# A change to a kernel

A Trainium2 kernel in raw Bass. Each change is traced through the code before it is run; then its result is given, and at the end why.

## The inputs

From the reference program:

~~~python
D_MODEL = 1024
BATCH = 1
SEQ = 256
DEPTH = 1
HEAD_DIM = D_MODEL // 16
N_FOX_HEADS = 8
N_MOBA_HEADS = 8
FOX_WIDTH = N_FOX_HEADS * HEAD_DIM
MOBA_WIDTH = N_MOBA_HEADS * HEAD_DIM
IN_COLS = 3 * FOX_WIDTH + N_FOX_HEADS + 3 * MOBA_WIDTH + 2 * D_MODEL
Q_BLOCK = 128
MOBA_BLOCK = 256
MOBA_TOPK = 3
MOBA_Q_CHUNK = 32
PEER_HEADS = 8
PEER_N_KEYS = 128
PEER_N_EXPERTS = PEER_N_KEYS * PEER_N_KEYS
PEER_TOPK = 16
PEER_QUERY_DIM = 256
PEER_HALF = PEER_QUERY_DIM // 2
PEER_TOKEN_CHUNK = 128
EPS = 1e-6
NEG = -1e30
kernel_name = "hybrid_fox_moba_peer_adaln_block"
_drawn_inputs = setup_inputs
def setup_inputs(seed: int = 0) -> dict:
    key = jax.random.key(seed)
    ks = jax.random.split(key, 20)
    D = D_MODEL
    nrm = lambda k, shape, s: jax.random.normal(k, shape, jnp.float32) * s
    return {
        "x": nrm(ks[0], (BATCH, SEQ, D), 1.0),
        "c": nrm(ks[1], (BATCH, D), 1.0),
        "w_ada": nrm(ks[2], (DEPTH, D, 6 * D), D ** -0.5),
        "b_ada": nrm(ks[3], (DEPTH, 6 * D), 0.02),
        "norm1_g": 1.0 + nrm(ks[4], (DEPTH, D), 0.05),
        "w_in": nrm(ks[5], (DEPTH, D, IN_COLS), D ** -0.5),
        "b_fgate": jnp.linspace(1.0, 4.0, N_FOX_HEADS, dtype=jnp.float32)[None, :] + nrm(ks[6], (DEPTH, N_FOX_HEADS), 0.1),
        "fox_q_g": 1.0 + nrm(ks[7], (DEPTH, HEAD_DIM), 0.05),
        "fox_k_g": 1.0 + nrm(ks[8], (DEPTH, HEAD_DIM), 0.05),
        "moba_q_g": 1.0 + nrm(ks[9], (DEPTH, HEAD_DIM), 0.05),
        "moba_k_g": 1.0 + nrm(ks[10], (DEPTH, HEAD_DIM), 0.05),
        "w_up_fox": nrm(ks[11], (DEPTH, FOX_WIDTH, D), FOX_WIDTH ** -0.5),
        "w_up_moba": nrm(ks[12], (DEPTH, MOBA_WIDTH, D), MOBA_WIDTH ** -0.5),
        "w_out": nrm(ks[13], (DEPTH, D, D), D ** -0.5),
        "norm2_g": 1.0 + nrm(ks[14], (DEPTH, D), 0.05),
        "w_peer_q": nrm(ks[15], (DEPTH, D, PEER_HEADS * PEER_QUERY_DIM), D ** -0.5),
        "peer_sub_keys": nrm(ks[16], (DEPTH, PEER_HEADS, 2, PEER_N_KEYS, PEER_HALF), PEER_HALF ** -0.5),
        "peer_u": nrm(ks[17], (DEPTH, PEER_N_EXPERTS, D), D ** -0.5),
        "peer_v": nrm(ks[18], (DEPTH, PEER_N_EXPERTS, D), (PEER_HEADS * PEER_TOPK) ** -0.5),
    }
def setup_inputs(seed=0):
    import zlib
    import numpy as np
    out = dict(_drawn_inputs(seed))
    spreads = {}
    factors = {'b_ada': 3.555,
     'norm1_g': 3.81,
     'fox_q_g': 8.0,
     'fox_k_g': 8.0,
     'moba_q_g': 8.0,
     'moba_k_g': 8.0,
     'norm2_g': 7.963}
    for name, (base, spread) in spreads.items():
        noise = np.random.default_rng([zlib.crc32(name.encode()), seed]).standard_normal(out[name].shape)
        drawn = base * np.exp(spread * noise) if base else spread * noise
        out[name] = jnp.asarray(drawn.astype(out[name].dtype))
    for name, factor in factors.items():
        out[name] = (out[name] * factor).astype(out[name].dtype)
    return out
~~~

## The kernel

This version passes the check below. Parts that the changes do not touch are left out, as marked.

~~~python
import math
from contextlib import ExitStack
import concourse.bass as bass
from concourse import mybir
F32 = mybir.dt.float32
F32R = mybir.dt.float32r
U32 = mybir.dt.uint32
I32 = mybir.dt.int32
ALU = mybir.AluOpType
ACT = mybir.ActivationFunctionType
AX_X = mybir.AxisListType.X
P = 128
EPS = 1e-6
NEG = -1e30
HD = 64
HEADS = 8
TOPK = 16
LISTS = 2 * HEADS
# ... lines 19 to 21 left out
NW = 4
NHI = 6
NLO = 4
ND = 8
# ... lines 26 to 28 left out
QK = (QA, KA, QB, KB)
NZ_QKV = 6
LAG = 2
HEAD_PAIRS = HEADS // 2
LOW_ROW = 32
NZ = 10
NGATE = NZ - NZ_QKV
ADA = 12
ADA_FIRST = 4
# ... lines 38 to 41 left out
ITEMS = [(t, g, p) for t in range(2) for g in range(2) for p in range(HEAD_PAIRS)]
ALL_STEPS = len(ITEMS) + LAG + 1
ADA_LATE = {3: 6, 6: 7, 10: 8, 14: 9}
GATE2 = (10, 11)
ADA_LATE_FIRST = min(ADA_LATE.values())
# ... lines 47 to 53 stand in the diff
ALONE = 4
Y_PARTS = [[slice(0, 512), slice(512, 1024)], [slice(0, 512), slice(512, 768), slice(768, 1024)]]
LAST_PART = (1, 2)
def y_parts_before(t):
    return sum(len(parts) for parts in Y_PARTS[:t])
# ... lines 59 to 69 left out
def plan_buffers():
    order, waiting = [], list(BUFFERS)
    fills, last, table = {}, {}, []
    for n in range(ROWS):
        while waiting and waiting[0][1] <= n:
            order.insert(0, waiting.pop(0)[0]) if n else order.append(waiting.pop(0)[0])
        name = order.pop(0)
        order.append(name)
        table.append((name, fills.get(name, 0), last.get(name)))
# ... lines 79 to 84 stand in the diff
    if t == 0 and m < 2:
        return [m]
    return [m - 1, m] if m % 2 == 1 else []
def z_order(tiles):
    items = []
    behind = []
    for c in range(NZ_QKV):
        items += [("z", c, t) for t in range(tiles)]
        if c - 1 in ADA_DURING:
            items.append(("ada", ADA_DURING[c - 1]))
        if c == QA:
            items.append("f")
        if c == KB:
            items.append("Fcol")
    return items
def query_items(t, m):
    return [("qp", t, m)] + [("sc", t, m)] * (len(scored(t, m)) > 0)
def psum_plan(tiles):
    items = [("xT", t, h) for t in range(tiles) for h in range(2)]
    items += z_order(tiles)
    for u in range(ALL_STEPS):
        for what, i in (("S", u), ("PT", u - LAG), ("y", u - LAG - 1)):
            if 0 <= i < len(ITEMS):
                items.append((what,) + ITEMS[i])
# ... lines 109 to 115 stand in the diff
    items += [("up", 1, 1, 0), ("up", 1, 0, 1), ("up", 1, 1, 1)]
    items += [("mixT", 1, 0), ("ada", GATE2[0]), ("mixT", 1, 1)]
    items += [("o", 1, q) for q in range(2)]
    items.append(("ada", GATE2[1]))
    later = [(SLOT["h2T1"], 0, [("h2T", 1, h) for h in range(2)])]
    for t in range(tiles):
        later += [(slot, 1, query_items(t, m)) for m, slot in enumerate(SLOT["queries"][t]) if slot is not None]
    for _, _, keys in sorted(later, key=lambda entry: entry[:2]):
        items += keys
    return {key: n for n, key in enumerate(items)}
def gate_blocks(u):
    return range(sum(GATE_STEP[:u]), sum(GATE_STEP[:u + 1]))
def block_kernel(nc, x, small, b_ada, b_fgate, norm2_g, ada_t, in_t, up_t, out_t, peer_t, keys_t, peer_uv, out):
    T, D = x.shape[1], x.shape[2]
    TILES = T // P
    KD = D // P
# ... lines 132 to 139 left out
    chunks = [("ada", n) for n in range(ADA_FIRST)]
# ... lines 141 to 143 left out
    chunk_no = {key: n for n, key in enumerate(chunks)}
    assert [chunk_no[key] % NW for key in (("up", 0), ("up", 1), ("out", 0), ("out", 1))] == [2, 3, 0, 1]
    table = plan_buffers()
    with ExitStack() as ctx:
        def sb(name, shape, dt=F32):
            return ctx.enter_context(nc.sbuf_tensor(name, shape, dt))
        def sem(name):
            return ctx.enter_context(nc.semaphore(name))
        ring = sb("ring", [P, NW, KD, 512])
        kz = sb("kz", [P, 2, HEAD_PAIRS, 2, T])
        v_sb = sb("v_sb", [P, TILES, 2, GW])
        with ExitStack() as first:
            def sb_first(name, shape):
                return first.enter_context(nc.sbuf_tensor(name, shape, F32R))
            hT_hi = sb_first("hT_hi", [P, KD, T])
            hT_lo = sb_first("hT_lo", [P, KD, T])
            w_hi = sb_first("w_hi", [P, NHI, 512])
            w_lo = sb_first("w_lo", [P, NLO, 512])
            sel = sb_first("sel", [P, HEADS, P])
        extra = sb("extra", [P, 2 * D])
        sc = sb("sc", [P, LISTS * P])
        tT = sb("tT", [P, TILES, KD, P])
        skT = sb("skT", [P, LISTS, P])
        diag = sb("diag", [P, ND, P])
        spare = sb("spare", [P, 2 * D])
        pads = diag[:, 0, 0:(KD + 1) * (2 * ADA_FIRST - 1)].rearrange("p (k c) -> p k c", k=KD + 1)
        mod_rows = diag[0:ADA_FIRST, 4:8, :].rearrange("p a n -> p (a n)")
        x_sb = sb("x_sb", [P, TILES, D])
        gates = sb("gates", [P, TILES, 4, 512])
        hT = gates[:, 0, :, :].rearrange("p a n -> p (a n)").rearrange("p (k t) -> p k t", t=T)
        h2 = gates[:, 0, :, :].rearrange("p a n -> p (a n)").rearrange("p (t d) -> p t d", t=TILES)
        rows = sb("rows", [P, 5, D])
        wide = rows[:, 3, :]
        score = sb("score", [P, NS, 2, T])
# ... lines 178 to 192 stand in the diff
        yT = sb("yT", [P, TILES, 2, 4, P])
        dist_i = yT[:, 0, 0, :, :].rearrange("p b n -> p (b n)")[:, 0:T].bitcast(I32)
        qp = sb("qp", [P, 2, 2, P])
        sm = sb("sm", [P, 140])
# ... lines 197 to 214 left out
        ss = sb("ss", [P, TILES * HEADS])
        sq4 = sb("sq4", [P, 4])
        root_of_one = sb("root_of_one", [P, 1])
        nrm = sb("nrm", [P, 4, TILES * HEADS])
# ... lines 219 to 255 left out
        halves = peer_uv.rearrange("r (a d) -> (r a) d", d=D)
# ... lines 257 to 270 left out
        s_chunk = [sem(f"chunk_landed{n}") for n in range(NW)]
        s_peer = [sem(f"query_weights_landed{n}") for n in range(4)]
        s_keys = sem("sub_keys_landed")
# ... lines 274 to 283 left out
        s_gate = sem("gate_product_ready")
# ... lines 285 to 294 left out
        s_var = sem("variance_ready")
        s_root = sem("root_ready")
# ... lines 297 to 305 left out
        s_norm2_row = sem("second_norm_factor_row_ready")
# ... lines 307 to 312 left out
        s_h_hi = sem("hT_hi_ready")
        s_h_lo = sem("hT_lo_ready")
        s_turned = sem("q_or_k_turned")
        s_turned_read = sem("q_or_k_in_sbuf")
# ... lines 317 to 322 stand in the diff
        s_warm = sem("root_of_one_ready")
        s_g0 = sem("top_scores_shifted")
        s_g1 = sem("top_scores_exp")
        s_eid = sem("expert_ids_ready")
# ... lines 327 to 339 left out
        def bank(key):
            if key in turned_no:
                n = turned_no[key] % 2
                return ps_y[:, n * 512:(n + 1) * 512]
            return banks[plan[key] % NB]
        def await_item(eng, key):
            if key in turned_no:
                eng.wait_ge(s_turned, turned_no[key] + 1)
            else:
                eng.wait_ge(s_item, plan[key] + 1)
        def read(ins, key):
            return ins.then_inc(s_turned_read if key in turned_no else s_bank[plan[key] % NB], 1)
        def await_read(eng, key):
            if key in turned_no:
                eng.wait_ge(s_turned_read, turned_no[key] + 1)
            else:
                eng.wait_ge(s_bank[plan[key] % NB], plan[key] // NB + 1)
        def await_chunk_read(eng, n):
# ... lines 358 to 362 left out
            elif m == QA:
                await_item(eng, ("z", QA, TILES - 1))
            else:
                eng.wait_ge(s_w_lo, (m + 1) * KD - PLAIN)
        def await_block(eng, j):
            n, k = j // KD, j % KD
            if k < KD - 1:
                eng.wait_ge(s_w_used, n * (KD - 1) + k + 1 - PLAIN)
            elif n < NZ_QKV:
                await_item(eng, ("z", n, TILES - 1))
            else:
                eng.wait_ge(s_gate, (n - NZ_QKV + 1) * TILES)
        def await_first_use(eng, name):
            if name in "VS":
                await_item(eng, ("qp", 1, 3))
            elif name == "E":
                await_item(eng, ("qp", 1, 5))
            elif name[0] == "K":
                await_item(eng, ("qp", 1, 7))
            elif name == "G":
                await_read(eng, ("up", 1, 1, 1))
            elif name in "WX":
                eng.wait_ge(s_h2, 2 * TILES)
            else:
                await_item(eng, {"0": ("o", 1, 0), "1": ("o", 1, 1), "2": ("up", 1, 1, 0), "3": ("up", 1, 1, 1)}[name[1]])
# ... lines 388 to 391 left out
        def _(sp):
            def chunk(n):
                what, m = chunks[n]
                if n >= NW:
                    await_chunk_read(sp, n - NW)
                dst = ring[:, n % NW, :, :]
                src = {"ada": ada_t, "z": in_t, "up": up_t, "out": out_t}[what][m]
                sp.dma_start(dst, src).then_inc(s_chunk[n % NW], 16)
            def peer_run(m, r):
                first, last = peer_from[m][r:r + 2]
                sp.dma_start(peer_runs[m][r], peer_t[m, :, first:last, :]).then_inc(s_peer[m], 16)
            sp.dma_start(sm[:], small).then_inc(s_small, 16)
            sp.dma_start(x_sb[:], x[0].rearrange("(t p) d -> p t d", p=P)).then_inc(s_x, 16)
            for n in range(ADA_FIRST - 1):
                chunk(n)
            n, part = ADA_FIRST - 1, KD // 2
            sp.dma_start(ring[:, n, 0:part, :], ada_t[n, :, 0:part, :]).then_inc(s_ada_half, 16)
            sp.dma_start(ring[:, n, part:KD, :], ada_t[n, :, part:KD, :]).then_inc(s_chunk[n], 16)
# ... lines 410 to 420 stand in the diff
            await_item(sp, ("y", 1, 1, HEAD_PAIRS - 1))
            for r in range(2):
                peer_run(1, r)
# ... lines 424 to 430 stand in the diff
            peer_run(3, 1)
            await_item(sp, ("qp", 1, 1))
            peer_run(3, 2)
            for t in range(TILES):
                for n, cut in enumerate(Y_PARTS[t]):
                    if (t, n) != LAST_PART:
                        sp.wait_ge(s_yrow, y_parts_before(t) + n + 1)
                        sp.dma_start(out[0, t * P:(t + 1) * P, cut], x_sb[:, t, cut]).then_inc(s_stored, 16)
            sp.wait_ge(s_stored, 16 * y_parts_before(TILES))
        @block.gpsimd
        def _(pool):
# ... lines 442 to 468 left out
            for n in range(ROWS):
# ... lines 470 to 480 left out
                if n >= ROWS - SPLIT:
                    late = n - ROWS + SPLIT
                    pool.wait_ge(s_late_id, 2)
                    pool.indirect_dma_start(
                        u_row(n), None, halves,
                        bass.IndirectOffsetOnAxis(ap=late_id[:, 0, late:late + 1], axis=0)).then_inc(s_uv[name], 16)
# ... lines 487 to 490 left out
            for late in range(SPLIT):
                pool.indirect_dma_start(
                    v_row(ROWS - SPLIT + late), None, halves,
                    bass.IndirectOffsetOnAxis(ap=late_id[:, 1, late:late + 1], axis=0)).then_inc(s_late_v[late], 16)
        @block.vector
        def _(dve):
            steps = [0]
            def link(ins):
                steps[0] += 1
                ins.then_inc(s_dve, 1)
                dve.wait_ge(s_dve, steps[0])
            roots = [0]
            def inverse_root(n, count):
                v, r, q, m = (nrm[:, j, 0:count] for j in range(4))
                roots[0] += 1
                dve.tensor_scalar(v, ss[:, 0:count], 1.0 / n, EPS, ALU.mult, ALU.add).then_inc(s_var, 1)
                dve.wait_ge(s_root, roots[0])
                link(dve.reciprocal(r, q))
                link(dve.tensor_tensor(m, r, r, ALU.mult))
                link(dve.tensor_tensor(m, m, v, ALU.mult))
                link(dve.tensor_scalar(m, m, -0.5, 1.5, ALU.mult, ALU.add))
                link(dve.tensor_tensor(v, r, m, ALU.mult))
            def partials(first, last):
                for j in range(first, last):
                    n, k = j // KD, j % KD
                    acc = ada_sums(n)
                    no = chunk_no["ada", n]
                    w = ring[:, no % NW, k, :]
                    if k == 0:
                        dve.wait_ge(s_chunk[no % NW], 16 * (no // NW + 1))
# ... lines 521 to 526 left out
            def low_parts(first, last):
                for j in range(first, min(last, NZ * KD)):
                    n, k = j // KD, j % KD
                    dve.wait_ge(s_w_hi, j + 1 - PLAIN)
                    if j >= PLAIN + NLO:
                        await_block(dve, j - NLO)
# ... lines 533 to 582 left out
            def h_low():
                for n in range(KD // 2):
                    cut = slice(2 * n, 2 * n + 2)
# ... lines 586 to 601 left out
            def forget_sums():
# ... lines 603 to 607 left out
                dve.tensor_tensor(F_parts[LOW_ROW:LOW_ROW + HEADS, :], a, F_parts[0:HEADS, :].bitcast(F32),
                                  ALU.subtract).then_inc(s_F_lo, 1)
            z_seen = [0]
            def norm_piece(c_, piece):
                first = QK.index(c_) * TILES
                if piece < TILES:
                    t = piece
                    dve.wait_ge(s_sq, TILES + first + t + 1)
# ... lines 616 to 619 left out
                elif piece <= 2 * TILES:
                    t = piece - TILES - 1
                    key = ("z", c_, t)
                    if z_seen[0] >= 2:
                        pc, pt = [(a, b) for a in QK for b in range(TILES)][z_seen[0] - 2]
                        await_item(dve, ("qkT", pc, pt))
# ... lines 626 to 632 left out
            for c_ in range(NZ_QKV):
# ... lines 634 to 651 left out
                if c_ == VB:
                    await_item(dve, "Fcol")
                    read(dve.tensor_copy(fcol[:].rearrange("p t h -> p (t h)"),
                                         bank("Fcol")[:, 0:TILES * HEADS]), "Fcol")
                    await_read(dve, "Fcol")
            def between(u):
# ... lines 658 to 660 left out
                first = ADA_LATE_FIRST * KD + sum(ADA_STEP[:u])
                partials(first, first + ADA_STEP[u])
            def attention():
                for u in range(ALL_STEPS):
                    if u < len(ITEMS):
# ... lines 666 to 668 left out
                        await_item(dve, key)
                        if u >= NS:
                            await_item(dve, ("PT",) + ITEMS[u - NS])
# ... lines 672 to 682 left out
                        await_read(dve, key)
                        dve.tensor_reduce(mx[:, g, 2 * p:2 * p + 2], score[:, u % NS, :, 0:nk], AX_X,
                                          ALU.min).then_inc(s_sc_max, 1)
                    if 1 <= u <= len(ITEMS):
                        t, g, p = ITEMS[u - 1]
                        dve.wait_ge(s_exp, u)
                        dve.reciprocal(rsum[:, g, 2 * p:2 * p + 2], rsum[:, g, 2 * p:2 * p + 2]).then_inc(s_inv, 1)
                    between(u)
            def norm2_scale():
                for n in (8, 9):
                    await_read(dve, ("ada", n))
                dve.wait_ge(s_g2, 16)
                dve.scalar_tensor_tensor(out=rows[:, 1, :], in0=rows[:, 1, :], scalar=1.0, in1=g2_row,
                                         op0=ALU.add, op1=ALU.mult).then_inc(s_norm2_row, 1)
                dve.wait_ge(s_norm2_row, 1)
            def up(t, c_, g):
                key = ("up", t, c_, g)
                cut = wide[:, c_ * 512:(c_ + 1) * 512]
                to = tmp[:, 0, :] if g else cut
                await_item(dve, key)
                dve.wait_ge(s_sigmoid, 4 * t + 2 * c_ + g + 1)
                if t and g == 0:
                    await_item(dve, ("mixT", t - 1, c_))
                read(dve.tensor_tensor(to, gates[:, t, 2 * g + c_, :], bank(key)[:], ALU.mult), key)
                await_read(dve, key)
# ... lines 708 to 735 stand in the diff
                    if half >= found:
                        for l in range(n):
                            ins = dve.max(values(l)[:, cut], scores(l))
                        link(ins)
                        for l in range(n):
                            ins = dve.max_index(indices(l)[:, cut], values(l)[:, cut], scores(l))
                        link(ins)
                    if half == 0:
                        for l in range(n):
                            ins = dve.match_replace(scores(l), values(l)[:, cut], scores(l), -3.0e38)
                        link(ins)
            def choose_first():
                await_read(dve, ("sc", 0, 0))
# ... lines 749 to 771 left out
                dve.scalar_tensor_tensor(out=eid[:, 0:EARLY], in0=pf[:, 0:EARLY], scalar=float(P),
                                         in1=pf[:, EARLY:2 * EARLY], op0=ALU.mult, op1=ALU.add).then_inc(s_eid, 1)
            def choose_keys(t, n):
                h, nh = GROUPS[t][n]
                await_read(dve, ("sc", t, h + nh - 1))
# ... lines 777 to 793 left out
            def choose_experts(t, n):
# ... lines 795 to 797 left out
                at = t * P + h * TOPK
                gt = g_sb[:, at:at + nk].rearrange("p (h k) -> p h k", k=TOPK)
                dve.tensor_tensor(gt, tp, tp[:, :, 0:1].to_broadcast([P, nh, TOPK]),
                                  ALU.subtract).then_inc(s_g0, 1)
# ... lines 802 to 822 left out
                dve.scalar_tensor_tensor(out=eid[:, at:at + nk][:, new], in0=m[:, new], scalar=float(P), in1=d[:, new],
                                         op0=ALU.mult, op1=ALU.add).then_inc(s_eid, nh)
# ... lines 825 to 834 left out
            def part_ids():
                dve.wait_ge(s_eid, NG + 1)
                for part in range(2):
                    dve.tensor_scalar(late_id[:, part, :], eid[:, ROWS - SPLIT:ROWS], 2.0, float(part),
                                      ALU.mult, ALU.add).then_inc(s_late_id, 1)
# ... lines 840 to 844 left out
            def dots(pair):
                for n in (2 * pair, 2 * pair + 1):
                    dve.wait_ge(s_uv[table[n][0]], 16 * (table[n][1] + 1))
                    at = n % (2 * TOPK)
                    dve.tensor_tensor_reduce(u_row(n), u_row(n), h2[:, n // P, :], 1.0, 0.0,
                                             ALU.mult, ALU.add, adot[:, at:at + 1]).then_inc(s_dot, 1)
            def finish(t):
                product = tmp[:].rearrange("p a n -> p (a n)")
                before = y_parts_before(t)
                for n, cut in enumerate(Y_PARTS[t]):
                    if t == 0 and n == 1:
                        dve.wait_ge(s_added, P)
                    else:
                        dve.wait_ge(s_y, t + min(n, 1) + 1)
                    dve.tensor_tensor(product[:, cut], ps_y[:, cut], rows[:, 4, cut], ALU.mult).then_inc(s_ytaken, 1)
                    dve.wait_ge(s_ytaken, before + n + 1)
# ... lines 861 to 873 stand in the diff
            for c_ in range(2):
                up(1, c_, 1)
            choose_keys(0, 0)
            choose_pairs(0, 0)
            choose_experts(0, 0)
            for half in range(2):
                lay(first_behind, half, lambda half=half: out_part(1, half))
            lay(first_behind, 1, lambda: norm2(1))
# ... lines 882 to 889 left out
        def _(act):
            rooted = [0]
            def root(count):
                rooted[0] += 1
                act.wait_ge(s_var, rooted[0])
                act.activation(nrm[:, 2, 0:count], nrm[:, 0, 0:count], ACT.Sqrt).then_inc(s_root, 1)
# ... lines 896 to 901 left out
            for t in range(TILES):
                squared = gates[:, 1, 2 * t:2 * t + 2, :].rearrange("p a n -> p (a n)")
                act.activation(squared, x_sb[:, t, :], ACT.Square, accum_out=ss[:, t:t + 1]).then_inc(s_sq, 1)
            root(TILES)
            act.wait_ge(s_zero_f, 2)
            act.activation(kz[:].rearrange("p g a j t -> p (g a j) t"),
                           fx[:, 0, :].unsqueeze(1).to_broadcast([P, 4 * HEAD_PAIRS, T]), ACT.Copy).then_inc(s_zero_k, 1)
            act.wait_ge(s_summed, ADA_FIRST)
            act.activation(mod_rows, ps_y[0:ADA_FIRST, 0:512], ACT.Copy).then_inc(s_mod_rows, 1)
# ... lines 911 to 919 left out
            def h_high():
                await_read(act, ("xT", 0, 1))
                await_read(act, ("xT", 1, 1))
                for n in range(KD // 2):
                    cut = slice(2 * n, 2 * n + 2)
                    act.activation(hT_hi[:, cut, :], hT[:, cut, :], ACT.Copy).then_inc(s_h_hi, 1)
            def round_weights(first, last):
                for j in range(first, min(last, NZ * KD)):
                    n, k = j // KD, j % KD
                    no = chunk_no["z", n]
                    if k == 0 or j == PLAIN:
                        act.wait_ge(s_chunk[no % NW], 16 * (no // NW + 1))
                    if j >= PLAIN + NHI:
                        await_block(act, j - NHI)
                    act.activation(w_hi[:, j % NHI, :], ring[:, no % NW, k, :], ACT.Copy).then_inc(s_w_hi, 1)
# ... lines 935 to 940 left out
            def forget_high():
                act.wait_ge(s_F, 1)
                act.activation(F_parts[0:HEADS, :], fx[0:HEADS, 1, :], ACT.Copy).then_inc(s_F_hi, 1)
            qk_items = [("z", a, b) for a in QK for b in range(TILES)]
            qk = 0
            def qk_out(c_, t):
                key = ("qkT", c_, t)
                await_item(act, key)
# ... lines 949 to 960 left out
            def row_out(n):
                key = ("ada", n)
                await_item(act, key)
                read(act.activation(ada_sums(n), bank(key)[:], ACT.Copy), key)
            for c_ in range(NZ_QKV):
# ... lines 966 to 981 left out
                for t in range(TILES):
                    key = ("z", c_, t)
                    await_item(act, key)
                    if c_ in QK:
                        if qk >= 2:
                            await_read(act, qk_items[qk - 2])
                        act.activation(tmp[:, qk % 2, :], bank(key)[:], ACT.Square).then_inc(s_sq, 1)
# ... lines 989 to 996 left out
            def between(u):
                for m in gates_done(u):
                    act.wait_ge(s_gate, m + 1)
                    act.activation(gates[:, m % TILES, m // TILES, :], ps_y[:, (m % 2) * 512:(m % 2 + 1) * 512],
                                   ACT.Copy).then_inc(s_gz, 1)
# ... lines 1002 to 1012 left out
            def attention():
                for u in range(ALL_STEPS):
# ... lines 1015 to 1030 left out
                    if 0 <= u - LAG < len(ITEMS):
# ... lines 1032 to 1034 left out
                        await_item(act, key)
                        read(act.activation(pT[:, i % 2, 0:t + 1, :, :].rearrange("p m j n -> p (m j n)"),
                                            bank(key)[:, 0:(t + 1) * 2 * P], ACT.Copy), key)
                    if 0 <= u - LAG - 1 < len(ITEMS):
                        t, g, p = ITEMS[u - LAG - 1]
                        key = ("y", t, g, p)
                        await_item(act, key)
                        for j in range(2):
                            rows_j = slice(HD * j, HD * (j + 1))
                            ins = act.activation(yT[rows_j, t, g, p, :], bank(key)[rows_j, j * P:(j + 1) * P], ACT.Copy)
                        read(ins, key)
                    between(u)
            def to_tT(t, name, h):
                key = (name, t, h)
                await_item(act, key)
# ... lines 1050 to 1061 stand in the diff
                act.activation(root_of_one[:], ones[:, 0:1], ACT.Sqrt).then_inc(s_warm, 1)
            def queries(t, m):
                key = ("qp", t, m)
                await_item(act, key)
                read(act.activation(qp[:, m % 2, :, :],
                                    bank(key)[:, 0:2 * P].rearrange("p (a n) -> p a n", n=P), ACT.Copy), key)
                if scored(t, m):
                    key = ("sc", t, m)
                    first, width = scored(t, m)[0], 2 * P * len(scored(t, m))
                    at = sc_list(t, 2 * first)
                    await_item(act, key)
# ... lines 1073 to 1086 left out
            def weights_of(rows_):
                first, count = rows_[0], len(rows_)
                at = first % (2 * TOPK)
                some = slice(first % TOPK, first % TOPK + count)
                act.wait_ge(s_dot, first + count)
                act.activation(gel[:, some], adot[:, at:at + count], ACT.Gelu_apprx_tanh).then_inc(s_gelu, 1)
# ... lines 1093 to 1120 left out
            for h in range(2):
                lay(behind, SLOT["h2T1"], lambda h=h: to_tT(1, "h2T", h))
            for t in range(TILES):
                for m, slot in enumerate(SLOT["queries"][t]):
                    if slot is not None:
                        lay(behind, slot, lambda t=t, m=m: queries(t, m))
# ... lines 1127 to 1139 stand in the diff
                to_tT(0, "h2T", h)
            queries(0, 0)
            for h in range(2):
                to_tT(1, "mixT", h)
            choice(0, 0)
# ... lines 1145 to 1148 left out
            cut = Y_PARTS[t][n]
            act.wait_ge(s_yrow, y_parts_before(TILES))
            act.dma_start(out[0, t * P:(t + 1) * P, cut], x_sb[:, t, cut]).then_inc(s_stored, 16)
        @block.tensor
        def _(pe):
            def fill(key):
                n = plan[key]
                if n >= NB:
                    pe.wait_ge(s_bank[n % NB], n // NB)
                return banks[n % NB]
            def done(ins):
                return ins.then_inc(s_item, 1)
            def chunk(key):
                n = chunk_no[key]
                pe.wait_ge(s_chunk[n % NW], 16 * (n // NW + 1))
                return ring[:, n % NW, :, :]
# ... lines 1165 to 1172 left out
            def ada_first(n):
                to = ps_y[0:ADA_FIRST, 0:512]
                mine = slice(ADA_FIRST - 1 - n, 2 * ADA_FIRST - 1 - n)
                pe.wait_ge(s_ada_half if n == ADA_FIRST - 1 else s_chunk[n], 16)
                for k in ADA_PE[n]:
                    if n == ADA_FIRST - 1 and k >= KD // 2:
                        pe.wait_ge(s_chunk[n], 16)
                    pe.matmul(to, pads[:, k, mine], ring[:, n, k, :], start=(n == 0 and k == ADA_PE[0][0]), stop=False)
                pe.wait_ge(s_acc, n + 1)
                pe.matmul(to, pads[:, KD, mine], sums_first[:, n % 2, :], start=False,
                          stop=(n == ADA_FIRST - 1)).then_inc(s_summed, 1)
# ... lines 1184 to 1197 left out
            def h_ready(t, k):
                if k % 4 == 3:
                    await_read(pe, ("xT", t, k // 4))
                else:
                    pe.wait_ge((s_h, s_h1)[t], k // 4 * 3 + k % 4 + 1)
            def fast_block(j, spots, ready):
# ... lines 1204 to 1206 left out
                hi, lo = w_hi[:, j % NHI, :], w_lo[:, j % NLO, :]
                pe.wait_ge(s_w_lo, j + 1 - PLAIN)
                for t, spot in enumerate(spots):
                    at = slice(t * P, (t + 1) * P)
# ... lines 1211 to 1217 left out
            def turn_qk(c_):
                for t in range(TILES):
                    key = ("qkT", c_, t)
                    await_read(pe, ("z", c_, t))
# ... lines 1222 to 1271 left out
            def attention():
                for u in range(ALL_STEPS):
                    if u < len(ITEMS):
                        t, g, p = ITEMS[u]
                        nk = (t + 1) * P
                        if t == 0 and p == 0:
                            for n in range(TILES):
                                await_read(pe, ("qkT", (QA, QB)[g], n))
                                await_read(pe, ("qkT", (KA, KB)[g], n))
                                await_read(pe, ("z", (VA, VB)[g], n))
# ... lines 1282 to 1291 left out
                    if 0 <= u - LAG < len(ITEMS):
# ... lines 1293 to 1296 left out
                        for m in range(t + 1):
                            for j in range(2):
                                at = (2 * m + j) * P
                                ins = pe.transpose(b[:, at:at + P], score[:, i % NS, j, m * P:(m + 1) * P], ident[:])
                        done(ins)
                    if 0 <= u - LAG - 1 < len(ITEMS):
                        i = u - LAG - 1
                        t, g, p = ITEMS[i]
                        b = fill(("y", t, g, p))
                        await_read(pe, ("PT", t, g, p))
                        for m in range(t + 1):
                            ins = pe.matmul(b[:, 0:2 * P], v_sb[:, m, g, p * P:(p + 1) * P],
                                            pT[:, i % 2, m, :, :].rearrange("p j n -> p (j n)"),
                                            start=(m == 0), stop=(m == t))
                        done(ins)
                    between(u)
# ... lines 1313 to 1342 stand in the diff
                    turn(("h2T", t, h), [h2[:, t, (4 * h + j) * P:(4 * h + j + 1) * P] for j in range(4)])
            def queries(t, m):
                pe.wait_ge(s_peer[m // 2], 16 * len(peer_runs[m // 2]))
                b = fill(("qp", t, m))
                for j in range(2):
                    at = m % 2 * 256 + j * P
                    for k in range(KD):
                        if k % 4 == 0:
                            await_read(pe, ("h2T", t, k // 4))
                        ins = pe.matmul(b[:, j * P:(j + 1) * P], peer_block(m // 2, k)[:, at:at + P], tT[:, t, k, :],
                                        start=(k == 0), stop=(k == KD - 1))
                done(ins)
                if scored(t, m):
                    b = fill(("sc", t, m))
                    pe.wait_ge(s_keys, 16)
                    for m_ in scored(t, m):
                        await_read(pe, ("qp", t, m_))
# ... lines 1360 to 1370 left out
            def add_rows(pair):
                for n in (2 * pair, 2 * pair + 1):
                    first, last = n % P == 0, n % P == P - 1
# ... lines 1374 to 1379 left out
            def add_last_rows():
                for cut in Y_PARTS[0]:
                    for n in range(ROWS - SPLIT, ROWS):
                        late = n - ROWS + SPLIT
                        if cut.start == 0:
                            pe.wait_ge(s_diag, n + 1)
                            pe.wait_ge(s_late_v[late], 16)
                        ins = pe.matmul(ps_y[:, cut], diag[:, n % ND, :], v_row(n)[:, cut],
                                        start=False, stop=n == ROWS - 1)
                    ins.then_inc(s_y, 1)
            attention()
            for n in range(3):
# ... lines 1392 to 1416 stand in the diff
                    stage()
                if pair == HEADS * PAIRS:
                    pe.wait_ge(s_ytaken, 2)
                if pair < NG * PAIRS - SPLIT // 2:
                    add_rows(pair)
            add_last_rows()
_INS = ["x", "small", "b_ada", "b_fgate", "norm2_g", "ada_t", "in_t", "up_t", "out_t", "peer_t", "keys_t", "peer_uv"]
def kernel(**inputs):
# ... lines 1425 to 1436 left out
    at = [0, 1024, 512] + [f_at + 8 + n * 512 for n in range(7)]
# ... lines 1438 to 1463 left out
~~~

## The check

Each version is built for the chip and then run in the instruction-level simulator with its race detector on. The run must end, and the outputs must be finite and agree with the reference within bounds. A version can fail by a data race, a semaphore race, a deadlock, NaN or inf, wrong values, a read of memory that it has not written, or a refusal by the build. The simulator fills memory that was never written with NaN and refuses most reads of bytes that still belong to an earlier tile. The race detector takes semaphore waits and drains, with what follows from them, as order. Queue order serves between TensorE's matmuls and transposes, except in the row-tile case below; on another engine it does not order a compute instruction's write after an earlier compute instruction's read, whatever the distance. It also counts as data races, when nothing orders them, two engines on one PSUM bank and 32-partition quadrant, reads included; two matmuls from different row tiles of one tiling mode into one bank and quadrant; and two Pool instructions in which different Q7 cores both read or both write the same 16 partitions, the cores being counted from each operand's start partition. A wait on an engine's compute instruction covers its earlier compute instructions. Most reads of SBUF or PSUM bytes last written under another tensor's name are refused, padding included.

## Change 1, to the kernel above

~~~diff
--- before.py
+++ after.py
@@ -47,7 +47,10 @@
 ADA_STEP = (3, 3, 3, 2, 3, 2, 2, 2, 2, 2, 2, 2, 2, 3, 2, 2, 2, 2, 7)
 GATE_STEP = (2, 2, 2, 2, 2, 3, 3, 2, 2, 1, 1, 2, 1, 1, 1, 2, 2, 1, 0)
 PAIRS = TOPK // 2
-OUT_WIDTH = (256, 512)
+OUT_PARTS = (((0, 512), (512, 256), (768, 256)), ((0, 512), (512, 512)))
+OUT_BLOCKS = [(n, k) for half in range(2) for n in range(2) for k in range(4 * half, 4 * half + 4)]
+NO = 6
+O_AHEAD = 4
 EARLY = 8
 ROWS = 2 * HEADS * TOPK
 SPLIT = 2
@@ -79,6 +82,11 @@
         fills[name] = fills.get(name, 0) + 1
         last[name] = n
     return table
+def out_parts_before(t):
+    return sum(len(parts) for parts in OUT_PARTS[:t])
+def out_columns(t, q):
+    first, width = OUT_PARTS[t][q]
+    return slice(first, first + width)
 def lay(behind, slot, stage):
     behind.setdefault(slot, []).append(stage)
 def scored(t, m):
@@ -109,7 +117,7 @@
         if u in ADA_LATE:
             items.append(("ada", ADA_LATE[u]))
     items += [("up", 0, 0, 0), ("up", 0, 0, 1), ("up", 0, 1, 0), ("mixT", 0, 0), ("up", 0, 1, 1), ("mixT", 0, 1)]
-    items += [("o", 0, q) for q in range(4)]
+    items += [("o", 0, q) for q in range(3)]
     items.append(("up", 1, 0, 0))
     items += [("h2T", 0, h) for h in range(2)]
     items += query_items(0, 0)
@@ -178,15 +186,23 @@
         pT = spare[:, D:2 * D].rearrange("p (i m j n) -> p i m j n", i=2, m=TILES, j=2)
         qT = x_sb[:].rearrange("p t d -> p (t d)").rearrange("p (g a t) -> p g a t", g=2, t=T)
         tmp = sb("tmp", [P, 2, 512])
-        g2_row = extra[:, 0:D]
         xn_row1 = extra[:, 0:D]
         flat = score[:, 0:2, :, :].rearrange("p i a n -> p (i a n)")
+        g2_row = flat[:, 0:D]
         qn = flat.rearrange("p (a n) -> p a n", n=512)
         sums_first = flat.rearrange("p (a n) -> p a n", a=2)
         cand = flat[:, 0:2 * NCAND].rearrange("p (h n) -> p h n", h=2)
         i16f = flat[:, 256:256 + 4 * TOPK].rearrange("p (l k) -> p l k", k=TOPK)
         pw = flat[:, 512:512 + 8 * TOPK].bitcast(U32)
         pf = flat[:, 640:640 + 4 * TOPK]
+        hi_blocks = hT_hi[:].rearrange("p k t -> p (k t)").rearrange("p (s n) -> p s n", n=512)
+        lo_blocks = hT_lo[:].rearrange("p k t -> p (k t)").rearrange("p (s n) -> p s n", n=512)
+        mix_hi = w_hi[:, 0:2, :].rearrange("p a n -> p (a n)").rearrange("p (k n) -> p k n", n=P)
+        mix_lo = w_hi[:, 2:4, :].rearrange("p a n -> p (a n)").rearrange("p (k n) -> p k n", n=P)
+        def out_hi(i):
+            return hi_blocks[:, i % NO, :] if i % NO < 4 else w_hi[:, i % NO, :]
+        def out_lo(i):
+            return lo_blocks[:, i % NO, :] if i % NO < 4 else w_lo[:, i % NO - 4, :]
         def ada_sums(n):
             r, h = MOD_ROW[(n - ADA_FIRST) // 2], n % 2
             return rows[:, r, h * HALF:(h + 1) * HALF]
@@ -317,6 +333,10 @@
         s_w_hi = sem("weights_hi_ready")
         s_w_lo = sem("weights_lo_ready")
         s_w_used = sem("weight_block_multiplied")
+        s_o_hi = sem("output_weights_hi_ready")
+        s_o_lo = sem("output_weights_lo_ready")
+        s_o_used = sem("output_weights_multiplied")
+        s_mix_hi = sem("mixed_half_hi_ready")
         s_x1 = sem("x1_ready")
         s_sq4 = sem("x1_squares_summed")
         s_h2 = sem("h2_half_ready")
@@ -410,11 +430,11 @@
             sp.wait_ge(s_zero, 2)
             for r, at in zip(MOD_ROW, (2, 3, 4, 5)):
                 sp.dma_start(rows[0:1, r, :], b_ada[0:1, at * D:(at + 1) * D]).then_inc(s_bias, 16)
-            for n in range(ADA_FIRST, len(chunks)):
+            for n in range(ADA_FIRST, len(chunks) - 1):
                 chunk(n)
-            await_block(sp, NZ * KD - 1)
+            await_item(sp, ("PT",) + ITEMS[-1])
             sp.dma_start(g2_row, norm2_g[0].partition_broadcast(P)).then_inc(s_g2, 16)
-            sp.dma_start(skT[:], keys_t).then_inc(s_keys, 16)
+            chunk(len(chunks) - 1)
             await_item(sp, ("S", 1, 1, HEAD_PAIRS - 1))
             sp.dma_start(x_sb[:], x[0].rearrange("(t p) d -> p t d", p=P)).then_inc(s_x, 16)
             peer_run(0, 0)
@@ -424,7 +444,8 @@
             await_item(sp, ("up", 0, 1, 1))
             for r in range(1, 4):
                 peer_run(2, r)
-            sp.wait_ge(s_norm2_row, 1)
+            await_item(sp, ("o", 0, len(OUT_PARTS[0]) - 1))
+            sp.dma_start(skT[:], keys_t).then_inc(s_keys, 16)
             peer_run(2, 0)
             peer_run(3, 0)
             await_item(sp, ("up", 1, 1, 1))
@@ -708,28 +729,57 @@
                 if g:
                     dve.tensor_tensor(cut, cut, to, ALU.add).then_inc(s_xn, 1)
                     dve.wait_ge(s_xn, TILES + t * 2 + c_ + 1)
-            def out_part(t, q):
+            def low_out(first, last):
+                for i in range(first, last):
+                    n, k = OUT_BLOCKS[i]
+                    dve.wait_ge(s_o_hi, i + 1)
+                    dve.tensor_tensor(out_lo(i), ring[:, chunk_no["out", n] % NW, k, :], out_hi(i).bitcast(F32),
+                                      ALU.subtract).then_inc(s_o_lo, 1)
+            def low_mix(h):
+                key = ("mixT", 0, h)
+                some = slice(4 * h, 4 * h + 4)
+                dve.wait_ge(s_mix_hi, h + 1)
+                read(dve.tensor_tensor(mix_lo[:, some, :], bank(key)[:].rearrange("p (a n) -> p a n", n=P),
+                                       mix_hi[:, some, :].bitcast(F32), ALU.subtract), key)
+            def out_sum(t, q):
                 key = ("o", t, q)
-                width = OUT_WIDTH[t]
-                cut = slice(q * width, (q + 1) * width)
+                cut = out_columns(t, q)
+                width = OUT_PARTS[t][q][1]
                 product = tmp[:, q % 2, 0:width]
                 await_item(dve, key)
                 dve.wait_ge(s_x, 32)
                 read(dve.tensor_tensor(product, bank(key)[:, 0:width], rows[:, 0, cut], ALU.mult), key)
                 await_read(dve, key)
                 dve.tensor_tensor(x_sb[:, t, cut], x_sb[:, t, cut], product, ALU.add).then_inc(s_x1, 1)
-                dve.wait_ge(s_x1, t * 4 + q + 1)
+                dve.wait_ge(s_x1, out_parts_before(t) + q + 1)
+            def gained(t, q):
+                cut = out_columns(t, q)
                 link(dve.tensor_tensor(h2[:, t, cut], x_sb[:, t, cut], rows[:, 1, cut], ALU.mult))
-            def norm2(t):
-                parts = D // OUT_WIDTH[t]
-                dve.wait_ge(s_sq4, t * 4 + parts)
+            def norm2(t, late=()):
+                parts = len(OUT_PARTS[t])
+                v, r, q, m = (nrm[:, j, 0:1] for j in range(4))
+                dve.wait_ge(s_sq4, out_parts_before(t) + parts)
                 link(dve.tensor_reduce(ss[:, 0:1], sq4[:, 0:parts], AX_X, ALU.add))
-                inverse_root(D, 1)
+                roots[0] += 1
+                dve.tensor_scalar(v, ss[:, 0:1], 1.0 / D, EPS, ALU.mult, ALU.add).then_inc(s_var, 1)
+                for part in late[:1]:
+                    gained(t, part)
+                dve.wait_ge(s_root, roots[0])
+                link(dve.reciprocal(r, q))
+                link(dve.scalar_tensor_tensor(out=m, in0=r, scalar=v, in1=r, op0=ALU.mult, op1=ALU.mult))
+                link(dve.tensor_scalar(m, m, -0.5, 1.5, ALU.mult, ALU.add))
+                link(dve.tensor_tensor(v, r, m, ALU.mult))
                 for h in range(2):
                     cut = slice(h * HALF, (h + 1) * HALF)
+                    if h == 1:
+                        for part in late[1:]:
+                            gained(t, part)
                     dve.scalar_tensor_tensor(out=h2[:, t, cut], in0=h2[:, t, cut], scalar=nrm[:, 0, 0:1],
                                              in1=rows[:, 2, cut], op0=ALU.mult, op1=ALU.add).then_inc(s_h2, 1)
                 dve.wait_ge(s_h2, 2 * t + 2)
+            def out_part(t, q):
+                out_sum(t, q)
+                gained(t, q)
             def top16(values, indices, scores, n, found=0):
                 for half in range(2):
                     cut = slice(8 * half, 8 * half + 8)
@@ -861,13 +911,22 @@
                     dve.tensor_tensor(x_sb[:, t, cut], x_sb[:, t, cut], product[:, cut], ALU.add).then_inc(s_yrow, 1)
                 dve.wait_ge(s_yrow, y_parts_before(t + 1))
             attention()
-            for c_ in range(2):
-                for g in range(2):
-                    up(0, c_, g)
+            up(0, 0, 0)
+            low_out(0, 3)
+            up(0, 0, 1)
+            low_out(3, 4)
             norm2_scale()
-            for n in range(4):
-                out_part(0, n)
-            norm2(0)
+            up(0, 1, 0)
+            low_mix(0)
+            low_out(4, NO)
+            up(0, 1, 1)
+            low_out(NO, NO + O_AHEAD)
+            low_mix(1)
+            low_out(NO + O_AHEAD, len(OUT_BLOCKS))
+            for q in range(3):
+                out_sum(0, q)
+            gained(0, 0)
+            norm2(0, (1, 2))
             up(1, 0, 0)
             choose_first()
             up(1, 1, 0)
@@ -1050,12 +1109,12 @@
                 read(act.activation(tT[:, t, 4 * h:4 * h + 4, :],
                                     bank(key)[:].rearrange("p (a n) -> p a n", n=P), ACT.Copy), key)
             def squares(t, n):
-                act.wait_ge(s_x1, 4 * t + n + 1)
+                act.wait_ge(s_x1, out_parts_before(t) + n + 1)
                 if t:
                     act.wait_ge(s_h2, 2)
-                    act.wait_ge(s_sq4, 4 + n)
-                cut = slice(n * OUT_WIDTH[t], (n + 1) * OUT_WIDTH[t])
-                squared = diag[:, 4:8, :] if t else diag[:, 2 * n:2 * n + 2, :]
+                    act.wait_ge(s_sq4, out_parts_before(t) + n)
+                cut = out_columns(t, n)
+                squared = diag[:, 4:8, :] if t else diag[:, cut.start // P:cut.stop // P, :]
                 act.activation(squared.rearrange("p a n -> p (a n)"), x_sb[:, t, cut], ACT.Square,
                                accum_out=sq4[:, n:n + 1]).then_inc(s_sq4, 1)
             def warm_root():
@@ -1127,13 +1186,30 @@
             def run(slot):
                 for stage in behind.get(slot, ()):
                     stage()
+            def round_out(first, last):
+                for i in range(first, last):
+                    n, k = OUT_BLOCKS[i]
+                    no = chunk_no["out", n]
+                    act.wait_ge(s_chunk[no % NW], 16 * (no // NW + 1))
+                    if i >= NO:
+                        act.wait_ge(s_o_used, i - NO + 1)
+                    act.activation(out_hi(i), ring[:, no % NW, k, :], ACT.Copy).then_inc(s_o_hi, 1)
+            def high_mix(h):
+                key = ("mixT", 0, h)
+                await_item(act, key)
+                act.activation(mix_hi[:, 4 * h:4 * h + 4, :], bank(key)[:].rearrange("p (a n) -> p a n", n=P),
+                               ACT.Copy).then_inc(s_mix_hi, 1)
             attention()
             sigmoids(0)
+            act.wait_ge(s_gate, NGATE * TILES)
+            round_out(0, 4)
             sigmoids(1)
-            for h in range(2):
-                to_tT(0, "mixT", h)
+            high_mix(0)
+            round_out(4, NO + O_AHEAD)
+            high_mix(1)
+            round_out(NO + O_AHEAD, len(OUT_BLOCKS))
             warm_root()
-            for n in range(4):
+            for n in range(len(OUT_PARTS[0])):
                 squares(0, n)
             root(1)
             for h in range(2):
@@ -1313,30 +1389,50 @@
             def turn_wide(t, h):
                 pe.wait_ge(s_xn, TILES + 2 * t + h + 1)
                 turn(("mixT", t, h), [wide[:, (4 * h + j) * P:(4 * h + j + 1) * P] for j in range(4)])
-            def up(t, c_, g, first=0, last=4):
+            def up(t, c_, g):
                 await_read(pe, ("y", t, 0, 3))
                 await_read(pe, ("y", t, 1, 3))
                 w = chunk(("up", g)).rearrange("p (k a) n -> p k (a n)", a=2)
-                key = ("up", t, c_, g)
-                b = bank(key) if first else fill(key)
-                for k in range(first, last):
+                b = fill(("up", t, c_, g))
+                for k in range(4):
                     ins = pe.matmul(b[:], yT[:, t, g, k, :], w[:, k, c_ * 512:(c_ + 1) * 512],
                                     start=(k == 0), stop=(k == 3))
-                if last == 4:
+                done(ins)
+            def out_products(i, q):
+                n, k = OUT_BLOCKS[i]
+                first, width = OUT_PARTS[0][q]
+                cut = slice(first % 512, first % 512 + width)
+                key = ("o", 0, q)
+                b = bank(key) if k else fill(key)
+                await_read(pe, ("mixT", 0, k // 4))
+                pe.wait_ge(s_o_lo, i + 1)
+                hi, lo = out_hi(i)[:, cut], out_lo(i)[:, cut]
+                pe.matmul(b[:, 0:width], mix_hi[:, k, :], hi, start=(k == 0), stop=False)
+                pe.matmul(b[:, 0:width], mix_lo[:, k, :], hi, start=False, stop=False)
+                return pe.matmul(b[:, 0:width], mix_hi[:, k, :], lo, start=False, stop=(k == KD - 1))
+            def out_first():
+                for i in range(4):
+                    out_products(i, 0).then_inc(s_o_used, 1)
+                turn_wide(0, 1)
+                for i in range(4, 8):
+                    out_products(i, 1)
+                    out_products(i, 2).then_inc(s_o_used, 1)
+                for i in range(8, 11):
+                    out_products(i, 0).then_inc(s_o_used, 1)
+                done(out_products(11, 0))
+                for q in range(1, 3):
+                    for i in range(12, 16):
+                        ins = out_products(i, q)
                     done(ins)
-            def out_part(t, q, halves=(0, 1)):
-                width = OUT_WIDTH[t]
-                w = chunk(("out", q * width // 512))
-                at = q * width % 512
-                key = ("o", t, q)
-                for half in halves:
-                    b = bank(key) if half else fill(key)
-                    await_read(pe, ("mixT", t, half))
-                    for k in range(4 * half, 4 * half + 4):
-                        ins = pe.matmul(b[:, 0:width], tT[:, t, k, :], w[:, k, at:at + width],
-                                        start=(k == 0), stop=(k == KD - 1))
-                if 1 in halves:
-                    done(ins)
+            def out_part(q):
+                w = chunk(("out", q))
+                key = ("o", 1, q)
+                b = fill(key)
+                for k in range(KD):
+                    if k % 4 == 0:
+                        await_read(pe, ("mixT", 1, k // 4))
+                    ins = pe.matmul(b[:], tT[:, 1, k, :], w[:, k, :], start=(k == 0), stop=(k == KD - 1))
+                done(ins)
             def turn_h2(t):
                 for h in range(2):
                     pe.wait_ge(s_h2, 2 * t + h + 1)
@@ -1392,25 +1488,18 @@
                 up(0, n // 2, n % 2)
             turn_wide(0, 0)
             up(0, 1, 1)
-            for n in range(2):
-                out_part(0, n, (0,))
-            turn_wide(0, 1)
-            for n in range(2, 4):
-                out_part(0, n, (0,))
-            for n in range(4):
-                out_part(0, n, (1,))
+            out_first()
             up(1, 0, 0)
-            up(1, 1, 0, last=1)
             turn_h2(0)
             queries(0, 0)
-            up(1, 1, 0, first=1)
+            up(1, 1, 0)
             for c_ in range(2):
                 up(1, c_, 1)
             turn_wide(1, 0)
             ada_row(GATE2[0])
             turn_wide(1, 1)
             for n in range(2):
-                out_part(1, n)
+                out_part(n)
             ada_row(GATE2[1])
             for pair in range(NG * PAIRS):
                 for stage in behind.get(pair, ()):
~~~

### Trace

1. Hunks in order.
   - `OUT_WIDTH` becomes `OUT_PARTS`, `OUT_BLOCKS`, `NO=6`, `O_AHEAD=4`, with the helpers `out_parts_before` and `out_columns`.
   - `psum_plan`: three `("o",0,q)` items instead of four.
   - `g2_row` moves from `extra` to `flat` (score slots 0 and 1). New views over `hT_hi`, `hT_lo`, `w_hi`, `w_lo`.
   - Four new semaphores.
   - SP: last chunk after `g2_row`; `await_block` replaced by an item wait; `skT` load moved behind `("o",0,2)`.
   - DVE: `low_out`, `low_mix`, `out_sum`, `gained`, a rewritten `norm2`, new main order.
   - ACT: `squares`, `round_out`, `high_mix`.
   - PE: `out_products`, `out_first`, `out_part(q)`, `up` no longer split.

2. Which bytes do the new views share? The `first` stack closes before `extra` is allocated. If freed space is handed out from the same start, the offsets per partition are: `hT_hi` 0–8192, `hT_lo` –16384, `w_hi` –28672, `w_lo` –36864, `sel` –40960; then `extra` 0–8192, `sc` –16384, `tT` –24576, `skT` –32768, `diag` –36864, `spare` –45056. So output blocks in slots 0–3 lie on `extra` and `sc`; slots 4 and 5 (`w_hi` 4–5, `w_lo` 0–1) fill `skT`; `mix_hi` is on `tT[:,0]`, `mix_lo` on `tT[:,1]`.

3. Can the new writes hit live projection data? ACT runs `act.wait_ge(s_gate, NGATE * TILES)`, i.e. 8, before `round_out(0, 4)`. The `await_block` line reads the last block's use as exactly that value. Every `hT_hi`, `hT_lo`, `w_hi` and `w_lo` read is then finished. DVE writes `out_lo` only after `s_o_hi` and `mix_lo` only after `s_mix_hi`, both from later ACT instructions. Ordered.

4. Can later owners overwrite the blocks early? `skT` and `peer_run(2,0)` follow `await_item(sp, ("o", 0, 2))`, the last PE use. ACT writes `tT[:,0]` after item `("h2T",0,h)`, and `tT[:,1]` after `("mixT",1,h)`, both behind `out_first`; `sc` is filled behind it too. `squares(0,n)` writes `diag`, which is `w_lo` 2–3 and outside the new slots. Each later owner writes under its own name before reading. The destinations of `peer_runs` are left out. The former wait of run (2,0) on `s_norm2_row` suggests that this run covers `extra`, and its new wait covers `extra`; whether an earlier run touches it cannot be seen.

5. Is `g2_row` in `flat` loaded over live scores? `flat` holds 2·2·256 = 1024 floats, exactly D. SP waits for PT of `ITEMS[-1]`, PE's last read of score slots 0 and 1, and that transpose depends on the finished probabilities. `norm2_scale` waits `s_g2` 16, then `s_norm2_row` 1 before `choose_first` can write `pw` or `pf` there. No collision.

6. Does SP block itself? `ADA_STEP` sums to 48 = 6·8, with 41 done after u=17 and the last 7 at u=18. The chunk list is partly left out; the slot assertion agrees with `out` 1 being last, in the slot of `ada` 11. Even if it waits until u=18, nothing in attention waits for `g2_row` or this chunk. `skT` waits for `("o",0,2)`, and `s_keys` is first needed in `queries(0,0)`, after `out_first`. No cycle.

7. PSUM order. PE's `done` order is up 000, 001, 010, mixT 00, up 011, then in `out_first` mixT 01, o 0, o 1, o 2. That is the plan's order, so `s_item` agrees. o 0 is filled before mixT 01 although later in the plan; bank counters are per bank. `ps_y` takes two banks, so NB would be 6 (its line is left out): o 0, 1 and 2 then follow up 000, 001 and 010, all read by DVE already. The three groups lie in separate banks, so the interleaved `start` flags clear nothing of one another: the Trainium skill's PSUM page confines the clearing to one bank and its written quadrants.

8. The mixT bank has two readers. ACT reads it in `high_mix`; DVE waits `s_mix_hi` ≥ h+1, then reads and does the only `read` increment. PE refills after that, and ACT's read is covered transitively. No simultaneous access.

9. The six-slot ring of blocks. i=0..5 need no release. ACT i=6 needs `s_o_used` ≥ 1, i=9 needs 4. PE's i=0..3 need `s_o_lo` 1..4 and `low_mix(0)`; DVE supplies those before `low_out(6,10)`, and ACT runs `high_mix(0)` before i=4. PE releases 4, then waits in `turn_wide(0,1)` for `s_xn` 4, produced by DVE `up(0,1,1)` ahead of `low_out(6,10)`. PE i=4..7 raise the count to 8, after the second of two products, so both column parts are covered. ACT finishes i=9, then `high_mix(1)`; DVE finishes 10, then `low_mix(1)`.

10. Last trips: i=10 needs 5, i=13 needs 8, i=14 needs 9, i=15 needs 10. PE i=8 and 9 need `s_o_lo` 9 and 10 and mixT 01, all available; i=10 needs `s_o_lo` 11, available once i=4 was released. Releases reach 11. Blocks 12–15 sit in slots 0–3 and persist through both q=1 and q=2. Neither a cycle nor an early overwrite remains: DVE's `out_lo(i)` write follows `s_o_hi`, behind ACT's `s_o_used` wait.

11. Is the arithmetic right? n selects the 512-column half and k the contraction block; q=1 takes columns 0:256 and q=2 256:512 of n=1. Starts occur at k=0 (i=0 and i=4), stops at k=7 (i=11 and i=15). hi·hi + lo·hi + hi·lo omits only lo·lo. All matmul operands are F32R tiles written by ACT or DVE; subtractions read `bitcast(F32)` views. DVE's `low_mix` has one PSUM input. Legal.

12. Counts in the norm. `s_x1` runs 1..3 for t=0 and 4..5 for t=1; `s_sq4` waits are 3 and 5. Square widths 512, 256, 256 match diag slices 0:4, 4:6, 6:8. `tmp[:,0]` is reused at q=2 after `s_x1` 1.

13. Is `v` in `norm2` visible without `link`? Its write raises `s_var`; ACT waits, then raises `s_root`, which DVE awaits before `scalar=v`. Later steps are linked, including the overwrite of `v`. m = r·v·r gives the same Newton step. For h=0 the scale needs `gained(0,0)`, linked; for h=1 parts 1 and 2 are both linked first. `rows[:,1]` is ready from `norm2_scale`, and `h2` overwrites gates of tile 0 only after all four `up(0,…)` have awaited their reads. Closed.

14. PE `up(1,1,0)` now runs whole after `queries(0,0)`, in the plan's order; DVE takes it after `choose_first`, whose score item precedes it. No wait turns back.

15. No fault follows from the printed lines. The riskiest new access is reuse of freed projection buffers, `skT` above all, closed by `await_item(sp, ("o", 0, len(OUT_PARTS[0]) - 1))`; next is the six-slot ring, closed by `act.wait_ge(s_o_used, i - NO + 1)`. What remains is the unseen placement of the peer weights. The forecast is a pass.

Verdict before the run: it passes the check (chance of passing: 82 in 100).

### Result

The version passed the check. It also gave the right result on a Trainium2 chip.

## Why change 1 passed

A near version deadlocked:

~~~text
DeadlockException: Deadlock detected!
simulate(): machine quiescent with 13 timeline(s) still parked — deadlock:
  Core 0: ACT waits for PE, PE waits for ACT.
  Core 0: ACT is stuck at I-3738 (Activation, kernel.py:1200): psum_item_ready (Sem128) is 78 and must be >= 79. PE I-6303 (Matmult, kernel.py:1414) would add 1, but comes 15 instructions after I-6285, where PE is stuck; 41 more instructions would add to it.
  Core 0: PE is stuck at I-6285 (EventSemaphore, just before kernel.py:1412): bank_read0 (Sem129) is 13 and must be >= 14. ACT I-3771 (Activation, kernel.py:1125) would add 1, but comes 21 instructions after I-3738, where ACT is stuck; 6 more instructions would add to it.
[cut]
~~~

From that version to this one:

~~~diff
--- before.py
+++ after.py
@@ -117,6 +117,6 @@
         if u in ADA_LATE:
             items.append(("ada", ADA_LATE[u]))
-    items += [("up", 0, 0, 0), ("up", 0, 0, 1), ("up", 0, 1, 0), ("mixT", 0, 0), ("up", 0, 1, 1), ("o", 0, 0)]
-    items += [("mixT", 0, 1), ("o", 0, 1), ("o", 0, 2)]
+    items += [("up", 0, 0, 0), ("up", 0, 0, 1), ("up", 0, 1, 0), ("mixT", 0, 0), ("up", 0, 1, 1), ("mixT", 0, 1)]
+    items += [("o", 0, q) for q in range(3)]
     items.append(("up", 1, 0, 0))
     items += [("h2T", 0, h) for h in range(2)]
@@ -1390,15 +1390,13 @@
                 pe.wait_ge(s_xn, TILES + 2 * t + h + 1)
                 turn(("mixT", t, h), [wide[:, (4 * h + j) * P:(4 * h + j + 1) * P] for j in range(4)])
-            def up(t, c_, g, first=0, last=4):
+            def up(t, c_, g):
                 await_read(pe, ("y", t, 0, 3))
                 await_read(pe, ("y", t, 1, 3))
                 w = chunk(("up", g)).rearrange("p (k a) n -> p k (a n)", a=2)
-                key = ("up", t, c_, g)
-                b = bank(key) if first else fill(key)
-                for k in range(first, last):
+                b = fill(("up", t, c_, g))
+                for k in range(4):
                     ins = pe.matmul(b[:], yT[:, t, g, k, :], w[:, k, c_ * 512:(c_ + 1) * 512],
                                     start=(k == 0), stop=(k == 3))
-                if last == 4:
-                    done(ins)
+                done(ins)
             def out_products(i, q):
                 n, k = OUT_BLOCKS[i]
~~~

The easiest place to break is numbering. `await_item` waits for `plan[key] + 1` on one shared counter, so the order in `psum_plan` must equal the order of PE's `done` calls. `out_first` opens o 0 early, but `done(out_products(11, 0))` comes after `turn_wide(0, 1)`. The passing plan keeps `("mixT", 0, 1)` ahead of the three `("o", 0, q)` items.

The near plan lists `("o", 0, 0)` first. Its mixT 01 is then entry 78, so `high_mix(1)` waits for 79. PE's mixT 01 completion gives only 78; the 79th increment is the final matmul of o 0. That matches ACT stuck on `psum_item_ready` 78. PE is, from the source position, at `await_read(pe, ("mixT", 0, k // 4))`, first needed for half 1 at i=8. Entry 78 with NB = 6 gives bank 0 and read count 14, as printed. That read comes from DVE's `low_mix(1)`, which waits for ACT's `s_mix_hi`; the ACT instruction the message names is only a later increment of the same counter.

In the passing version mixT 01 is entry 77 and its wait is met at 78. The rule comes from the code and the message. The `up` signature change is inert here.

The trace in hindsight. The forecast was right, and step 7 decided it: it compared PE's `done` order with the plan and noted that o 0 is filled before mixT 01 yet finished later. Steps 9 and 10 closed the block ring with correct counts. Step 7's "NB would be 6" rested on a left-out line; the near version's 78 and 14 confirm it (78 // 6 + 1 = 14, bank 0). Step 4's peer-weight destinations and step 6's chunk list also rested on left-out lines. The pass, with the race detector on, settles the doubt about early peer loads over `extra` for the simulator; the right result on the chip is one observation in its favour.

To carry over. When accumulation groups are opened early and interleaved with other PE items, check that the plan lists items in the order of their completion increments, since each wait is a position in that one count.
